# A change to a kernel

A Trainium2 kernel in raw Bass. Each change is traced through the code before it is run; then its result is given, and at the end why.

## The inputs

From the reference program:

~~~python
D_MODEL = 1024
BATCH = 1
SEQ = 256
DEPTH = 2
D_MIX = D_MODEL
N_MIXERS = 4
GROUP_W = D_MIX // N_MIXERS
MLA_HEADS = 4
MLA_V = GROUP_W // MLA_HEADS
MLA_NOPE = MLA_V
MLA_ROPE = MLA_NOPE // 2
MLA_Q_RANK = D_MODEL // 4
MLA_KV_RANK = D_MODEL // 8
ROPE_THETA = 10000.0
MAX_START = 4096
CONV_CH = GROUP_W
CONV_K = 3
GMLP_GROUPS = 4
GMLP_CHUNK = 128
NSA_HEADS = 4
NSA_DH = GROUP_W // NSA_HEADS
CMP_LEN = 32
CMP_STRIDE = 16
CMP_HIDDEN = 4 * NSA_DH
SEL_LEN = 64
N_SELECT = 16
WINDOW = 512
Q_BLOCK = 128
FORCE_SCORE = 1e4
D_FF = 7 * D_MODEL // 2
N_EXPERTS = 8
TOP_K = 2
EPS = 1e-6
NEG = -1e30
IN_SIZES = (MLA_Q_RANK, MLA_KV_RANK, MLA_ROPE,
            CONV_CH, CONV_CH, CONV_CH,
            GROUP_W, GROUP_W,
            NSA_HEADS * NSA_DH,
            NSA_DH, NSA_DH, NSA_DH, NSA_DH, NSA_DH, NSA_DH,
            NSA_HEADS * 3)
D_IN = sum(IN_SIZES)
kernel_name = 'hybrid_mla_conv_gmlp_nsa_moe'
~~~

The reference program's inputs, by name, type and shape:

~~~text
x: float32 [1, 256, 1024]
positions: int32 [1, 256]
attn_norm: float32 [2, 1024]
w_in: float32 [2, 1024, 2348]
mla_q_norm: float32 [2, 256]
mla_w_uq: float32 [2, 256, 384]
mla_kv_norm: float32 [2, 128]
mla_w_ukv: float32 [2, 128, 512]
conv_w: float32 [2, 3, 256]
gmlp_ln: float32 [2, 256]
gmlp_w_s: float32 [2, 4, 128, 128]
gmlp_b_s: float32 [2, 4, 128]
nsa_pe_k: float32 [2, 32, 64]
nsa_w1_k: float32 [2, 2048, 256]
nsa_w2_k: float32 [2, 256, 64]
nsa_pe_v: float32 [2, 32, 64]
nsa_w1_v: float32 [2, 2048, 256]
nsa_w2_v: float32 [2, 256, 64]
group_norm: float32 [2, 4, 256]
w_o: float32 [2, 1024, 1024]
ffn_norm: float32 [2, 1024]
dense_w_gate: float32 [1, 1024, 3584]
dense_w_up: float32 [1, 1024, 3584]
dense_w_down: float32 [1, 3584, 1024]
moe_router: float32 [1, 1024, 8]
moe_w_gate: float32 [1, 8, 1024, 3584]
moe_w_up: float32 [1, 8, 1024, 3584]
moe_w_down: float32 [1, 8, 3584, 1024]
final_norm: float32 [1024]
~~~

## The kernel

This version passes the check below. Parts that the changes do not touch are left out, as marked.

~~~python
from contextlib import ExitStack
import concourse.bass as bass
from concourse import mybir
ALU = mybir.AluOpType
ACT = mybir.ActivationFunctionType
F32 = mybir.dt.float32
F32R = mybir.dt.float32r
I32 = mybir.dt.int32
AX_X = mybir.AxisListType.X
P = 128
EPS = 1e-6
NEG = -1e30
# ... lines 13 to 22 left out
W = 512
RING = 3
PARTS = 3
def hybrid_trunk(nc, x, positions, rope_inv, attn_norm, w_in, mla_q_norm, mla_w_uq, mla_kv_norm, mla_w_ukv,
# ... lines 27 to 29 left out
    _, SEQ, D = x.shape
    L = attn_norm.shape[0]
    NB = SEQ // P
    KT = D // P
    D_IN = w_in.shape[2]
    FF = dense_w_gate.shape[2]
    FS = FF // W
    E = moe_w_gate.shape[1]
# ... lines 38 to 43 left out
    at = [sum(sizes[:i]) for i in range(len(sizes) + 1)]
# ... lines 45 to 50 left out
    ORDER = [(0, 0, 0), (0, 0, 1), (1, 0, 0), (1, 0, 1)]
# ... lines 52 to 54 left out
    PIECES = len(ORDER)
# ... lines 56 to 58 left out
    WIDE = 2 * W
    MOE_CHUNKS = [(c, min(WIDE, FF - c)) for c in range(0, FF, WIDE)]
    MC = len(MOE_CHUNKS)
    M = E * MC
    MOE_ORDER = []
    for m in range(M + 1):
# ... lines 65 to 67 left out
        if m:
            MOE_ORDER += [(2, m - 1, i) for i in range(MOE_CHUNKS[(m - 1) % MC][1] // (W // 2))]
    assert len(MOE_ORDER) == E * PIECES
# ... lines 71 to 78 stand in the diff
        row_at[name] = rows
        rows += n
    assert rows <= P
    with ExitStack() as ctx:
        def sb(name, shape, dt=F32):
            return ctx.enter_context(nc.sbuf_tensor(name, shape, dt))
        def sem(name):
            return ctx.enter_context(nc.semaphore(name))
        bank = [ctx.enter_context(nc.psum_tensor(f"bank{i}", [P, W], F32)) for i in range(8)]
# ... lines 88 to 91 left out
        xs = sb("xs", [P, NB, D])
# ... lines 93 to 105 left out
        iota_s = sb("iota_s", [P, P])
# ... lines 107 to 146 left out
        w8 = sb("w8", [P, E])
# ... lines 148 to 152 left out
        gd = sb("gd", [P, 3, NB])
        rsg = sb("rsg", [P, 3, NB, E])
# ... lines 155 to 160 stand in the diff
        eqm = sb("eqm", [P, E])
        pick = sb("pick", [P, 3 * NB, E])
        col = sb("col", [P, 3 * NB])
        gm = sb("gm", [P, NB, P])
        gg = sb("gg", [P, NB, P])
        ggT = sb("ggT", [P, NB, P])
        keep = sb("keep", [P, NB, E])
        kval = sb("kval", [P, NB, E])
        ksel = sb("ksel", [P, 2, NB, E])
        kgate = sb("kgate", [P, 2, NB])
        krow_f = sb("krow_f", [P, 2, NB])
        krow = sb("krow", [P, 2, NB], mybir.dt.uint32)
        fetched = xT[:, :, :].rearrange("p k t -> p (k t)").rearrange("p (b n) -> p b n", b=NB)
        parked = nc.dram_tensor("parked", [(E - 1) * P, D], F32).ap()
        temporary = ExitStack()
        def tsb(name, shape):
            return temporary.enter_context(nc.sbuf_tensor(name, shape, F32))
        proj = tsb("proj", [P, NB, D_IN])
        gel = tsb("gel", [P, NB, 2 * GW])
# ... lines 180 to 186 left out
        in_h = projecting.enter_context(nc.sbuf_tensor("in_h", [P, 2, KT * W // 2], F32R))
        in_l = projecting.enter_context(nc.sbuf_tensor("in_l", [P, 2, KT * W // 2], F32R))
# ... lines 189 to 205 left out
        part_h = sb("part_h", [P, PARTS, KT * W // 2], F32R)
        part_l = sb("part_l", [P, PARTS, KT * W // 2], F32R)
        xh = sb("xh", [P, KT, SEQ], F32R)
        xl = sb("xl", [P, KT, SEQ], F32R)
# ... lines 210 to 215 stand in the diff
        landed = [sem(f"piece_landed{i}") for i in range(2 * RING)]
        s_hi = sem("high_part_ready")
        s_lo = sem("low_part_ready")
        s_used = sem("piece_used")
# ... lines 220 to 331 left out
        m_sg = sem("moe_silu_ready")
        m_hid = sem("moe_hidden_ready")
        m_hT = sem("moe_hidden_turned")
        m_hTh = sem("moe_hidden_turned_high")
        m_hTl = sem("moe_hidden_turned_low")
        m_gm = sem("moe_slot_matrices_ready")
        m_xep = sem("moe_rows_in_psum")
        m_xe = sem("moe_rows_high")
        m_xl = sem("moe_rows_low")
        m_ggp = sem("moe_gates_turned")
        m_ggT = sem("moe_gates_ready")
        m_ye = sem("moe_out_ready")
        m_ysp = sem("moe_scattered")
        m_add = sem("moe_added")
        m_park = sem("moe_out_parked")
# ... lines 347 to 352 stand in the diff
        def ring_ready(eng, q):
            eng.wait_ge(loaded[q % RING], 16 * (q // RING + 1))
# ... lines 355 to 358 left out
        def piece_ready(eng, f, j):
            eng.wait_ge(landed[j % (2 * RING)], f * (16 * PIECES // (2 * RING)) + 16 * (j // (2 * RING) + 1))
        def past(eng, signal, value):
            if not (isinstance(value, int) and value <= 0):
                eng.wait_ge(signal, value)
        wtile = [ring[:, s, :] for s in range(RING)]
        piece_in = [ring[:, j // 2, (j % 2) * (KT * W // 2):(j % 2 + 1) * (KT * W // 2)] for j in range(2 * RING)]
        def split_schedule(split, silu, product, turned_out):
            for j in range(PIECES + 1):
                if j - PARTS >= 0:
                    part, n, hh = ORDER[j - PARTS]
                    if (part, hh) == (0, 0) and n:
                        turned_out(n - 1)
                    if silu and (part, hh) == (0, 1):
                        silu(n)
                    if product and (part, hh) == (1, 1):
                        product(n)
                if j < PIECES:
                    split(j)
            turned_out(FS - 1)
        AHEAD = ((0, 1), (2,))
        def unless_ahead(f, split):
            def split_rest(j):
                if not (isinstance(f, int) and j in AHEAD[0]):
                    split(j)
            return split_rest
        LAST = M - 1
        def halves(m):
            return MOE_CHUNKS[m % MC][1] // W
        def turn_at(m, half):
# ... lines 389 to 400 stand in the diff
        EARLY = PARTS
# ... lines 402 to 437 left out
        def _(sp):
# ... lines 439 to 455 left out
            def load_mixer(l):
                q = chunk_mix[l]
                for j, (c, n) in enumerate(IN_CHUNKS):
# ... lines 459 to 464 left out
                    if q == 0:
                        sp.dma_start(half_chunk(0, 0, n), src[:, 0:KT // 2, :]).then_inc(s_first, 16)
                        sp.dma_start(half_chunk(0, 1, n), src[:, KT // 2:, :]).then_inc(loaded[0], 16)
# ... lines 468 to 473 left out
                    q += 1
# ... lines 475 to 486 stand in the diff
                    else:
                        src = wd[n * W + hh * W // 2:n * W + (hh + 1) * W // 2, :]
                        k = 2
# ... lines 490 to 512 stand in the diff
            for dst, src in row_loads[1::2]:
                sp.dma_start(dst, src).then_inc(s_rows, 16)
# ... lines 515 to 518 left out
            sp.wait_ge(s_over, 1)
            n_over = sp.value_load(over_i[0:1, 0:1], min_val=0, max_val=MAX_OVER)
# ... lines 521 to 527 stand in the diff
            sp.wait_ge(s_out, 16 * NB)
        @block.gpsimd
        def _(pool):
            pc_n = [0]
            def link(ins):
                pc_n[0] += 1
                ins.then_inc(s_pchain, 1)
                pool.wait_ge(s_pchain, pc_n[0])
# ... lines 536 to 556 left out
            for b in range(NB):
                link(pool.affine_select(out=cmask[:, b, :], in_=cmask[:, b, :], compare_op=ALU.is_ge, fill=NEG,
                                        base=b * P - (CMP_LEN - 1), pattern=[[-CMP_STRIDE, 16]],
                                        channel_multiplier=1))
# ... lines 561 to 566 stand in the diff
                pool.tensor_tensor(dst, src, neghalf[:, 0:n], ALU.pow).then_inc(signal, 1)
            for l in range(L):
# ... lines 569 to 583 left out
                for b in range(NB):
                    pool.wait_ge(s_hms, NB * l + b + 1)
# ... lines 586 to 593 stand in the diff
                past(pool, m_comb, n - NB + 1)
                pool.indirect_dma_start(out=fetched[:, b, :], out_offset=None, in_=parked,
                                        in_offset=bass.IndirectOffsetOnAxis(ap=krow[:, k, b:b + 1], axis=0)
                                        ).then_inc(m_fetch[n], 16)
            pool.wait_ge(s_ms, L + 1)
            root(ms[:, 0:NB], rs[:, 0:NB], NB, s_rs)
        @block.tensor
        def _(pe):
            def mm(o, lhsT, rhs, start, stop):
                return nc.tensor.matmul(o, lhsT, rhs, start=start, stop=stop)
# ... lines 604 to 845 left out
            def output(l):
# ... lines 847 to 863 left out
                for b in range(NB):
                    for j in range(2):
                        for k in (KT - 2, KT - 1):
# ... lines 867 to 873 stand in the diff
                        for k in range(4):
                            last = turn(bank[2 + b if blocks == 2 else 1][:, k * P:(k + 1) * P], hid[:, b, k * P:(k + 1) * P])
# ... lines 876 to 882 stand in the diff
                            past(pe, s_sg, c * FS + n)
                        if (part, hh) == (1, 0):
# ... lines 885 to 955 left out
            def scatter(m):
                pe.wait_ge(s_ye, m + 1)
                for b in range(NB):
                    for half in range(2):
                        last = mm(bank[6 - 2 * b + half][:, :], ggT[:, b, :], ye[:, half * W:(half + 1) * W],
                                  True, True)
                last.then_inc(s_ysp, 1)
            def gather_expert(e, r):
                if e == 0 and r == 0:
# ... lines 965 to 972 stand in the diff
                        last = mm(bank[7 if e else 6 + r][:, k * P:(k + 1) * P], xs[:, b, kk_ * P:(kk_ + 1) * P],
# ... lines 974 to 980 stand in the diff
            def scatter_last(r):
                if r == 0:
                    pe.wait_ge(m_ye, E)
                    pe.wait_ge(m_ggT, 1)
                b, half = divmod(r, 2)
                mm(bank[4 + r][:, :], ggT[:, b, :], ye[:, half * W:(half + 1) * W], True, True).then_inc(m_ysp, 1)
# ... lines 987 to 1007 stand in the diff
                    for half in range(n // W):
                        for k in range(ks):
                            kk_, at_ = i * ks + k, k * n + half * W
                            last = product3(bank[2 * part + half][:, :], xh[:, kk_, cs], xl[:, kk_, cs],
# ... lines 1012 to 1018 stand in the diff
                        for k in range(2):
                            kk_, at_ = 2 * i + k, k * D + side * W
                            hs_ = slice((kk_ % 4) * P, (kk_ % 4 + 1) * P)
                            last = product3(bank[4 + side][:, :], hTh[:, kk_ // 4, hs_], hTl[:, kk_ // 4, hs_],
                                            wh[:, at_:at_ + W], wl[:, at_:at_ + W],
                                            m % MC == 0 and kk_ == 0, m % MC == MC - 1 and kk_ == n // P - 1)
                last.then_inc(s_used, 1)
# ... lines 1026 to 1039 left out
            with pe.Fori(0, MAX_OVER) as i:
                with pe.If(n_over > i):
                    pe.wait_ge(s_ysa, i + 1)
                    gather(i)
# ... lines 1044 to 1050 stand in the diff
            act.wait_ge(s_vz, 1)
            for dst, src in row_loads[0::2]:
                act.dma_start(dst, src).then_inc(s_rows, 16)
            def copy(dst, src, scale=1.0):
                return nc.scalar.activation(dst, src, ACT.Copy, scale=scale)
            sq = [0]
            def square(src, scale, total):
# ... lines 1058 to 1074 left out
            def split(f, j):
                piece_ready(act, f, j)
                past(act, s_used, f * PIECES + (j - PARTS + 1))
                copy(part_h[:, j % PARTS, :], piece_in[j % (2 * RING)]).then_inc(s_hi, 1)
# ... lines 1079 to 1252 left out
                    def ffn(f, blocks, c=0):
                        def silu(n):
                            act.wait_ge(s_used, f * PIECES + (AT[0, n, 1] + 1))
                            past(act, s_hid, c * FS + n)
                            if blocks == 2:
                                act.wait_ge(s_hrs, NB)
                            for b in range(blocks):
                                i = nc.scalar.activation(sg[:, b, :], bank[b][:, :], ACT.Silu,
                                                         scale=rs[:, b:b + 1] if blocks == 2 else 1.0)
                            i.then_inc(s_sg, 1)
                        def turned_out(n):
                            act.wait_ge(s_hT, c * FS + (n + 1))
                            for b in range(blocks):
                                i = copy(hTh[:, b, :], bank[2 + b if blocks == 2 else 1][:, :])
                            i.then_inc(s_hTh, 1)
                        split_schedule(unless_ahead(f, lambda j: split(f, j)), silu, None, turned_out)
# ... lines 1269 to 1273 left out
            def rows_from(m):
                act.wait_ge(s_used, m * PIECES + (E + 2) * PIECES)
                copy(ye[:, 0:W], bank[4][:, :])
                copy(ye[:, W:], bank[5][:, :]).then_inc(s_ye, 1)
# ... lines 1278 to 1283 left out
            def gates_out(n):
                act.wait_ge(s_ggp, n + 1)
# ... lines 1286 to 1295 stand in the diff
                             columns("ffn", KT * (L - 1) + kk_))
                i.then_inc(m_xe, 1)
# ... lines 1298 to 1312 stand in the diff
                act.wait_ge(m_ggp, 1)
                copy(ggT[:, :, :].rearrange("p b t -> p (b t)"), bank[7][:, 0:NB * P]).then_inc(m_ggT, 1)
            rows_high(0, 0)
            rows_high(0, 1)
            for j in range(E * PIECES + 1):
# ... lines 1318 to 1322 left out
                if p in GATHER_AT:
                    rows_high(*GATHER_AT[p])
                if p in GATES_AT and GATES_AT[p] == E - 1:
# ... lines 1326 to 1332 stand in the diff
            n_over = act.value_load(over_i[0:1, 0:1], min_val=0, max_val=MAX_OVER)
# ... lines 1334 to 1339 left out
            act.wait_ge(s_h, 2 * L)
            mean_squares()
        @block.vector
        def _(dve):
            ch = [0]
            def link(ins):
                ch[0] += 1
                ins.then_inc(s_chain, 1)
                dve.wait_ge(s_chain, ch[0])
            def tt(o, a, b, op):
                return nc.vector.tensor_tensor(o, a, b, op)
            def ts(o, a, s1, s2, op0, op1=None):
                if op1 is None:
                    return nc.vector.tensor_scalar(o, a, s1, None, op0)
                return nc.vector.tensor_scalar(o, a, s1, s2, op0, op1)
            dve.wait_ge(s_const, 1)
# ... lines 1356 to 1369 stand in the diff
                j, hh = divmod(p, 2)
                dve.wait_ge(s_inh, 2 * NIN * l + p + 1)
                n, k = IN_CHUNKS[j][1], 0 if p else 2
                tt(half_part(in_l, p, n)[:, k:, :], half_chunk(chunk_mix[l] + j, hh, n)[:, k:, :],
                   half_part(in_h, p, n)[:, k:, :].bitcast(F32), ALU.subtract).then_inc(s_inl, 1)
            def first_low(l):
                dve.wait_ge(s_fh, l + 1)
                tt(first[:, 1, :].rearrange("p (k n) -> p k n", k=2), half_chunk(chunk_mix[l], 0, W)[:, 0:2, :],
                   first[:, 0, :].rearrange("p (k n) -> p k n", k=2).bitcast(F32), ALU.subtract).then_inc(s_fl, 1)
# ... lines 1379 to 1394 left out
            for l in range(L):
# ... lines 1396 to 1591 left out
                else:
                    for k in range(KT):
                        if k % 2 == 0:
                            dve.wait_ge(s_xh, k // 2 + 1)
                        i = nc.vector.scalar_tensor_tensor(
                            out=xl[:, k, :], in0=bank[FFN_BANK[k // 2]][:, (k % 2) * SEQ:(k % 2 + 1) * SEQ],
# ... lines 1598 to 1604 stand in the diff
                            past(dve, s_hT, c * FS + n)
                            for b in range(blocks):
                                if blocks == 2:
                                    i = nc.vector.scalar_tensor_tensor(
                                        out=hid[:, b, :], in0=bank[2 + b][:, :], scalar=rs[:, b:b + 1],
                                        in1=sg[:, b, :], op0=ALU.mult, op1=ALU.mult)
                                else:
                                    i = tt(hid[:, b, :], bank[2 + b][:, :], sg[:, b, :], ALU.mult)
                            i.then_inc(s_hid, 1)
                        def turned_out(n):
                            dve.wait_ge(s_hTh, c * FS + (n + 1))
                            for b in range(blocks):
# ... lines 1617 to 1623 stand in the diff
                    for half in range(2):
                        for b in range(NB):
                            tt(h[:, b, half * W:(half + 1) * W], h[:, b, half * W:(half + 1) * W],
                               bank[4 + 2 * b + half][:, :], ALU.add).then_inc(s_hd, 1)
# ... lines 1628 to 1656 left out
            def slots(n, key, done):
                ts(eqm[:, :], key, cnt[:, 0:1], None, ALU.is_equal).then_inc(s_col, 1)
                dve.wait_ge(s_col, COLS * n + 1)
                tt(pick[:, :, :], rsg[:, :, :, :].rearrange("p k b e -> p (k b) e"),
                   eqm[:, None, :].to_broadcast([P, 3 * NB, E]), ALU.mult).then_inc(s_col, 1)
                ts(cnt[:, 0:1], cnt[:, 0:1], 1.0, None, ALU.add).then_inc(s_col, 1)
                dve.wait_ge(s_col, COLS * n + 3)
                nc.vector.tensor_reduce(col[:, :], pick[:, :, :], AX_X, ALU.add).then_inc(s_col, 1)
                dve.wait_ge(s_col, COLS * n + 4)
                for b in range(NB):
                    ts(gm[:, b, :], iota_s[:, :], col[:, b:b + 1], col[:, NB + b:NB + b + 1],
                       ALU.is_equal, ALU.mult)
                    i = ts(gg[:, b, :], iota_s[:, :], col[:, b:b + 1], col[:, 2 * NB + b:2 * NB + b + 1],
                           ALU.is_equal, ALU.mult)
                i.then_inc(done, 1)
# ... lines 1672 to 1680 left out
            def add(m):
                dve.wait_ge(s_ysp, m + 1)
                for b in range(NB):
                    for half in range(2):
                        i = tt(h[:, b, half * W:(half + 1) * W], h[:, b, half * W:(half + 1) * W],
                               bank[6 - 2 * b + half][:, :], ALU.add)
                i.then_inc(s_yadd, 1)
# ... lines 1688 to 1698 stand in the diff
                        out=xl[:, kk_, cs], in0=bank[7 if e else 6 + r][:, k * P:(k + 1) * P],
                        scalar=columns("ffn", KT * (L - 1) + kk_), in1=xh[:, kk_, cs].bitcast(F32),
                        op0=ALU.mult, op1=ALU.subtract)
                i.then_inc(m_xl, 1)
# ... lines 1703 to 1721 stand in the diff
                link(ts(rt_a[:, :, :], oh[:, 0], 0.0, None, ALU.is_gt))
                for k in range(2):
# ... lines 1724 to 1730 left out
            def add_fetched(n):
# ... lines 1732 to 1734 left out
                nc.vector.scalar_tensor_tensor(out=h[:, b, :], in0=fetched[:, b, :], scalar=kgate[:, k, b:b + 1],
                                               in1=h[:, b, :], op0=ALU.mult, op1=ALU.add).then_inc(m_comb, 1)
            def add_last(r):
                dve.wait_ge(m_ysp, r + 1)
                b, half = divmod(r, 2)
                tt(h[:, b, half * W:(half + 1) * W], h[:, b, half * W:(half + 1) * W],
                   bank[4 + r][:, :], ALU.add).then_inc(m_add, 1)
            experts = iota_s[:, 0:E]
            slots(0, experts, m_gm)
            for j in AHEAD[1]:
# ... lines 1745 to 1751 stand in the diff
            link(tt(okey[:, 0, :], okey[:, 0, :], okey[:, 1, :], ALU.mult))
# ... lines 1753 to 1755 left out
            link(nc.vector.tensor_reduce(over_f[:, 1:], over_e[:, :, :], AX_X, ALU.add))
# ... lines 1757 to 1767 stand in the diff
                if p in FETCH_ADD_AT:
# ... lines 1769 to 1777 stand in the diff
                add_last(r)
            dve.wait_ge(m_add, 4)
# ... lines 1780 to 1786 stand in the diff
            with dve.Fori(0, MAX_OVER) as i:
# ... lines 1788 to 1794 stand in the diff
            for b in range(NB):
# ... lines 1796 to 1818 left out
~~~

## The check

Each version is built for the chip and then run in the instruction-level simulator with its race detector on. The run must end, and the outputs must be finite and agree with the reference within bounds. A version can fail by a data race, a semaphore race, a deadlock, NaN or inf, wrong values, a read of memory that it has not written, or a refusal by the build. The simulator fills memory that was never written with NaN and refuses most reads of bytes that still belong to an earlier tile. The race detector takes semaphore waits and drains, with what follows from them, as order. Queue order serves between TensorE's matmuls and transposes, except in the row-tile case below; on another engine it does not order a compute instruction's write after an earlier compute instruction's read, whatever the distance. It also counts as data races, when nothing orders them, two engines on one PSUM bank and 32-partition quadrant, reads included; two matmuls from different row tiles of one tiling mode into one bank and quadrant; and two Pool instructions in which different Q7 cores both read or both write the same 16 partitions, the cores being counted from each operand's start partition. A wait on an engine's compute instruction covers its earlier compute instructions. Most reads of SBUF or PSUM bytes last written under another tensor's name are refused, padding included.

## Change 1, to the kernel above

~~~diff
--- before.py
+++ after.py
@@ -71,8 +71,23 @@
     MOE_AT = {piece: j for j, piece in enumerate(MOE_ORDER)}
     def last_piece(part, m):
         return MOE_AT[part, m, MOE_CHUNKS[m % MC][1] // (W // 2) - 1]
-    SLOTS = P
+    SLOTS, FEW = P, P // 2
+    NARROW = (False, True, False, True, False, True, False, False)
+    NARROWS = sum(NARROW)
+    RANK_AT = [a for a in range(E) if not NARROW[a]] + [a for a in range(E) if NARROW[a]]
     MAX_OVER = 2 * SEQ // (SLOTS + 1)
+    assert len(NARROW) == E and not NARROW[0] and not NARROW[E - 1] and RANK_AT[0] == 0
+    MOE_NARROW = [NARROW[m // MC] for _, m, _ in MOE_ORDER]
+    WIDE_J = [j for j in range(len(MOE_ORDER)) if not MOE_NARROW[j]]
+    WIDE_N = {j: n for n, j in enumerate(WIDE_J)}
+    assert len(WIDE_J) == (E - NARROWS) * PIECES
+    def turns_before(m, low=False):
+        return sum((1 if NARROW[i // MC] else MOE_CHUNKS[i % MC][1] // W) for i in range(m)
+                   if not (low and NARROW[i // MC]))
+    def rounds_before(a, low=False):
+        return sum((1 if NARROW[i] else 2) for i in range(a) if not (low and NARROW[i]))
+    def parks_before(a):
+        return sum((2 if NARROW[i] else 1) for i in range(a))
     row_at, rows = {}, 0
     for name, n in (("attn", L * KT), ("ffn", L * KT), ("q", L * QR // P), ("kv", L * KVR // P),
                     ("group", L * KT), ("bs", L * 4), ("pe_k", L * 16), ("pe_v", L * 16)):
@@ -155,6 +170,15 @@
         cnt = sb("cnt", [P, 2])
         total = sb("total", [P, E])
         okey = sb("okey", [P, 2, E])
+        rank_key = sb("rank_key", [P, E])
+        rank_at = sb("rank_at", [P, E])
+        rank_cmp = sb("rank_cmp", [P, E, E])
+        rank = sb("rank", [P, E])
+        place = sb("place", [P, E])
+        cap = sb("cap", [P, E])
+        stays = sb("stays", [P, E])
+        order_f = sb("order_f", [P, E])
+        order_i = sb("order_i", [P, E], I32)
         over_e = sb("over_e", [P, MAX_OVER, E])
         over_f = sb("over_f", [P, 1 + MAX_OVER])
         over_i = sb("over_i", [P, 1 + MAX_OVER], I32)
@@ -210,6 +234,8 @@
         hTh = sb("hTh", [P, NB, W], F32R)
         hTl = sb("hTl", [P, NB, W], F32R)
         sg = sb("sg", [P, NB, W])
+        xn = sb("xn", [P, KT, FEW])
+        hTn = sb("hTn", [P, W])
         hid = y[:, 1, :].rearrange("p (s n) -> p s n", s=2)
         ye = y[:, 0, :]
         loaded = [sem(f"ring_loaded{i}") for i in range(RING)]
@@ -347,6 +373,7 @@
         m_row = sem("token_rows_known")
         m_fetch = [sem(f"token_rows_fetched{n}") for n in range(2 * NB)]
         m_comb = sem("token_rows_added")
+        m_ord = sem("expert_order_known")
         def columns(name, i):
             c = row_at[name] + i
             return cols[:, c:c + 1]
@@ -389,12 +416,14 @@
             if m == LAST:
                 return MOE_AT[2, m - 1, 1]
             return MOE_AT[0, m + 1, (0, min(2, 2 * halves(m + 1) - 1))[half]]
-        TURN_AT = {turn_at(m, half): (m, half) for m in range(M) for half in range(halves(m))}
+        TURN_AT = {turn_at(m, half): (m, half) for m in range(M)
+                   for half in range(1 if NARROW[m // MC] else halves(m))}
         GATES_AT = {MOE_AT[0, MC * e + 2, 1]: e for e in range(E)}
         ROWS_KNOWN_AT = MOE_AT[0, 1, 1]
         FETCH_ADD_AT = {MOE_AT[part, MC * (E - 1) + 2, i]: 2 * part + i // 2 for part in (0, 1) for i in (1, 3)}
         GATHER_AT = {at: (e + 1, r) for e in range(E - 1)
-                     for r, at in enumerate((MOE_AT[1, MC * e + 2, 1], MOE_AT[2, MC * e + 1, 1]))}
+                     for r, at in enumerate((MOE_AT[1, MC * e + 2, 1], MOE_AT[2, MC * e + 1, 1]))
+                     if r < (1 if NARROW[e + 1] else 2)}
         SILU_AT = {last_piece(0, m): m for m in range(M)}
         MULT_AT = {last_piece(1, m): m for m in range(M)}
         OUT_AT = {last_piece(2, MC * e + MC - 1): e for e in range(E)}
@@ -475,12 +504,12 @@
                 for c in range(0, D, W):
                     load(q, tiled(q), w_o[l, :, c:c + W].rearrange("(k p) n -> p k n", p=P))
                     q += 1
-            def load_ffn(f, l, wg, wu, wd):
+            def load_ffn(f, l, wg, wu, wd, g=0):
                 for j, (part, n, hh) in enumerate(ORDER):
                     if j < 2 * RING:
                         sp.wait_ge(*reader(MIX * (l + 1) - RING + j // 2))
-                    past(sp, s_hi, f * PIECES + (j - 2 * RING + 1))
-                    past(sp, s_lo, f * PIECES + (j - 2 * RING + 1))
+                    past(sp, s_hi, g * PIECES + (j - 2 * RING + 1))
+                    past(sp, s_lo, g * PIECES + (j - 2 * RING + 1))
                     if part < 2:
                         src = (wg, wu)[part][hh * D // 2:(hh + 1) * D // 2, n * W:(n + 1) * W]
                         k = KT // 2
@@ -490,23 +519,33 @@
                     sp.dma_start(piece_in[j % (2 * RING)].rearrange("p (k n) -> p k n", k=k),
                                  src.rearrange("(k p) n -> p k n", p=P)).then_inc(landed[j % (2 * RING)], 16)
             def load_experts():
+                expert = [0] * E
                 for j, (part, m, i) in enumerate(MOE_ORDER):
-                    e, (c, n) = m // MC, MOE_CHUNKS[m % MC]
+                    a, (c, n) = m // MC, MOE_CHUNKS[m % MC]
+                    if a and (part, m, i) == (0, MC * a, 0):
+                        if a == 1:
+                            sp.wait_ge(m_ord, 1)
+                        expert[a] = sp.value_load(order_i[0:1, a:a + 1], min_val=0, max_val=E - 1)
                     if j < 2 * RING:
                         sp.wait_ge(*reader(MIX * L - RING + j // 2))
-                    sp.wait_ge(s_hi, PIECES + j - 2 * RING + 1)
-                    sp.wait_ge(s_lo, PIECES + j - 2 * RING + 1)
+                    elif MOE_NARROW[j - 2 * RING]:
+                        sp.wait_ge(s_used, PIECES + j - 2 * RING + 1)
+                    else:
+                        sp.wait_ge(s_hi, PIECES + WIDE_N[j - 2 * RING] + 1)
+                        sp.wait_ge(s_lo, PIECES + WIDE_N[j - 2 * RING] + 1)
+                    w = (moe_w_gate, moe_w_up, moe_w_down)[part]
+                    w = w[0, bass.ds(expert[a], 1), :, :].rearrange("o k n -> (o k) n") if a else w[0, 0]
                     if part < 2:
                         k = KT * W // 2 // n
-                        src = (moe_w_gate, moe_w_up)[part][0, e, i * k * P:(i + 1) * k * P, c:c + n]
+                        src = w[i * k * P:(i + 1) * k * P, c:c + n]
                     else:
                         k = 2
-                        src = moe_w_down[0, e, c + i * k * P:c + (i + 1) * k * P, :]
+                        src = w[c + i * k * P:c + (i + 1) * k * P, :]
                     sp.dma_start(piece_in[j % (2 * RING)].rearrange("p (k n) -> p k n", k=k),
                                  src.rearrange("(k p) n -> p k n", p=P)).then_inc(landed[j % (2 * RING)], 16)
-            def load_moe(e, f):
+            def load_moe(e, f, g):
                 load_ffn(f, L - 1, *(w[0, bass.ds(e, 1), :, :].rearrange("o k n -> (o k) n")
-                                     for w in (moe_w_gate, moe_w_up, moe_w_down)))
+                                     for w in (moe_w_gate, moe_w_up, moe_w_down)), g)
             for b in range(NB):
                 sp.dma_start(h[:, b, :], x[0, b * P:(b + 1) * P, :]).then_inc(s_x[b], 16)
             sp.wait_ge(s_vz, 1)
@@ -521,7 +560,7 @@
             with sp.Fori(0, MAX_OVER) as i:
                 with sp.If(n_over > i):
                     e = sp.value_load(over_i[0:1, bass.ds(i + 1, 1)], min_val=0, max_val=E - 1)
-                    load_moe(e, i + (E + 1))
+                    load_moe(e, i + (E + 1), i + (E + 1 - NARROWS))
             for b in range(NB):
                 sp.wait_ge(s_y, 2 * L + b + 1)
                 sp.dma_start(out[0, b * P:(b + 1) * P, :], xs[:, b, :]).then_inc(s_out, 16)
@@ -561,6 +600,8 @@
                 link(pool.affine_select(out=cvalid[:, b:b + 1], in_=cvalid[:, b:b + 1], compare_op=ALU.is_ge,
                                         fill=0.0, base=b * P - (CMP_LEN - 1), pattern=[[0, 1]],
                                         channel_multiplier=1))
+            for r, a in enumerate(RANK_AT):
+                pool.memset(rank_at[:, r:r + 1], float(a))
             pool.tensor_copy(iota_s[:, :], iota_i[:, :]).then_inc(s_const, 1)
             def root(src, dst, n, signal):
                 link(pool.tensor_scalar(src, src, EPS, None, ALU.add))
@@ -586,8 +627,13 @@
                     root(ms[:, b:b + 1], rs[:, b:b + 1], 1, s_hrs)
             for e in range(E - 1):
                 pool.wait_ge(m_ye, e + 1)
-                pool.dma_start(parked[e * P:(e + 1) * P, :], ye).then_inc(m_park, 16)
-            pool.wait_ge(m_park, 16 * (E - 1))
+                if NARROW[e]:
+                    for side in range(2):
+                        pool.dma_start(parked[e * P:e * P + FEW, side * W:(side + 1) * W],
+                                       ye[side * FEW:(side + 1) * FEW, 0:W]).then_inc(m_park, 16)
+                else:
+                    pool.dma_start(parked[e * P:(e + 1) * P, :], ye).then_inc(m_park, 16)
+            pool.wait_ge(m_park, 16 * parks_before(E - 1))
             pool.wait_ge(m_row, 1)
             for n in range(2 * NB):
                 k, b = divmod(n, 2)
@@ -867,7 +913,7 @@
                             i = mm(bank[WO_BANK[b][j]][:, :], xT[:, k, b * P:(b + 1) * P], tiles[j][:, k, :],
                                    False, k == KT - 1)
                         i.then_inc(s_wo, 1)
-            def ffn(f, blocks, c=0):
+            def ffn(f, blocks, c=0, g=0):
                 def turn_hidden(n):
                     pe.wait_ge(s_hid, c * FS + (n + 1))
                     for b in range(blocks):
@@ -876,7 +922,7 @@
                     last.then_inc(s_hT, 1)
                 def piece(j):
                     part, n, hh = ORDER[j]
-                    pe.wait_ge(s_lo, f * PIECES + (j + 1))
+                    pe.wait_ge(s_lo, g * PIECES + (j + 1))
                     wh, wl = part_h[:, j % PARTS, :], part_l[:, j % PARTS, :]
                     if part < 2:
                         if (part, hh) == (0, 0):
@@ -965,8 +1011,17 @@
                     pe.wait_ge(s_xs, 1)
                 if r == 0:
                     pe.wait_ge(m_gm, e + 1)
-                if e:
-                    pe.wait_ge(m_xl, 2 * e + r)
+                if e and r == 0 and NARROW[e - 1]:
+                    pe.wait_ge(m_xe, rounds_before(e))
+                elif e:
+                    pe.wait_ge(m_xl, rounds_before(e, low=True) + r)
+                if NARROW[e]:
+                    for k in range(KT):
+                        for b in range(NB):
+                            last = mm(bank[7][:, k * FEW:(k + 1) * FEW], xs[:, b, k * P:(k + 1) * P],
+                                      gm[:, b, 0:FEW], b == 0, b == NB - 1)
+                    last.then_inc(m_xep, 1)
+                    return
                 for k in range(KT // 2):
                     for b in range(NB):
                         kk_ = KT // 2 * r + k
@@ -974,7 +1029,7 @@
                                   gm[:, b, :], b == 0, b == NB - 1)
                 last.then_inc(m_xep, 1)
             def turn_gates_last():
-                pe.wait_ge(m_xl, 2 * E)
+                pe.wait_ge(m_xl, rounds_before(E, low=True))
                 for b in range(NB):
                     last = turn(bank[7][:, b * P:(b + 1) * P], gg[:, b, :])
                 last.then_inc(m_ggp, 1)
@@ -987,21 +1042,60 @@
             def turn_moe(m, half):
                 if half == 0:
                     pe.wait_ge(m_hid, m + 1)
-                past(pe, m_hTl, sum(halves(i) for i in range(m)) + half)
-                for k in range(4):
+                if half == 0 and m and NARROW[(m - 1) // MC]:
+                    pe.wait_ge(m_hTh, turns_before(m))
+                else:
+                    past(pe, m_hTl, turns_before(m, low=True) + half)
+                for k in range(MOE_CHUNKS[m % MC][1] // (2 * P) if NARROW[m // MC] else 4):
                     last = turn(bank[6][:, k * P:(k + 1) * P], hid[:, half, k * P:(k + 1) * P])
                 last.then_inc(m_hT, 1)
-            def moe_piece(j):
+            def narrow_piece(j):
                 part, m, i = MOE_ORDER[j]
                 e, n = m // MC, MOE_CHUNKS[m % MC][1]
-                cs = slice((e % 2) * P, (e % 2 + 1) * P)
-                pe.wait_ge(s_lo, PIECES + j + 1)
-                wh, wl = part_h[:, j % PARTS, :], part_l[:, j % PARTS, :]
+                wide = n // 2
+                w = piece_in[j % (2 * RING)]
                 if part < 2:
                     ks = KT * W // 2 // n
                     if i == 0 and part == 0:
                         if m % MC == 0:
-                            pe.wait_ge(m_xl, 2 * (e + 1))
+                            pe.wait_ge(m_xe, rounds_before(e + 1))
+                        pe.wait_ge(m_sg, m)
+                    if i == 0 and part == 1:
+                        pe.wait_ge(m_hid, m)
+                    pe.wait_ge(landed[j % (2 * RING)], 16 * ((PIECES + j) // (2 * RING) + 1))
+                    for k in range(ks):
+                        for t in range(2):
+                            kk_, at_ = i * ks + k, k * n + t * wide
+                            last = mm(bank[2 * part][t * FEW:(t + 1) * FEW, 0:wide], xn[:, kk_, :],
+                                      w[:, at_:at_ + wide], kk_ == 0, kk_ == KT - 1)
+                else:
+                    if i == 0:
+                        pe.wait_ge(m_hTh, turns_before(m + 1))
+                    if i == 0 and m % MC == 0:
+                        pe.wait_ge(m_ye, e)
+                    pe.wait_ge(landed[j % (2 * RING)], 16 * ((PIECES + j) // (2 * RING) + 1))
+                    for k in range(2):
+                        for side in range(2):
+                            kk_, at_ = 2 * i + k, k * D + side * W
+                            t, c = divmod(kk_, wide // P)
+                            last = mm(bank[4][side * FEW:(side + 1) * FEW, :],
+                                      hTn[:, c * P + t * FEW:c * P + (t + 1) * FEW], w[:, at_:at_ + W],
+                                      m % MC == 0 and kk_ == 0, m % MC == MC - 1 and kk_ == n // P - 1)
+                last.then_inc(s_used, 1)
+            def moe_piece(j):
+                part, m, i = MOE_ORDER[j]
+                e, n = m // MC, MOE_CHUNKS[m % MC][1]
+                if NARROW[e]:
+                    narrow_piece(j)
+                    return
+                cs = slice((e % 2) * P, (e % 2 + 1) * P)
+                pe.wait_ge(s_lo, PIECES + WIDE_N[j] + 1)
+                wh, wl = part_h[:, WIDE_N[j] % PARTS, :], part_l[:, WIDE_N[j] % PARTS, :]
+                if part < 2:
+                    ks = KT * W // 2 // n
+                    if i == 0 and part == 0:
+                        if m % MC == 0:
+                            pe.wait_ge(m_xl, rounds_before(e + 1, low=True))
                         past(pe, m_sg, m)
                     if i == 0 and part == 1:
                         past(pe, m_hid, m)
@@ -1012,7 +1106,7 @@
                                             wh[:, at_:at_ + W], wl[:, at_:at_ + W], kk_ == 0, kk_ == KT - 1)
                 else:
                     if i % 2 == 0:
-                        pe.wait_ge(m_hTl, sum(halves(c) for c in range(m)) + i // 2 + 1)
+                        pe.wait_ge(m_hTl, turns_before(m, low=True) + i // 2 + 1)
                     if i == 0 and m % MC == 0:
                         past(pe, m_ye, e)
                     for side in range(2):
@@ -1044,7 +1138,7 @@
                     turn_gates(i)
                     pe.wait_ge(s_xl, i + 5)
                     pe.wait_ge(s_ggT, i + 1)
-                    ffn(i + (E + 1), 1, i + 1)
+                    ffn(i + (E + 1), 1, i + 1, i + (E + 1 - NARROWS))
                     scatter(i)
         @block.scalar
         def _(act):
@@ -1286,10 +1380,15 @@
                 copy(ggT[:, :, :].rearrange("p b t -> p (b t)"), bank[3][:, 0:NB * P]).then_inc(s_ggT, 1)
             def split_moe(j):
                 act.wait_ge(landed[j % (2 * RING)], 16 * ((PIECES + j) // (2 * RING) + 1))
-                act.wait_ge(s_used, PIECES + j - PARTS + 1)
-                copy(part_h[:, j % PARTS, :], piece_in[j % (2 * RING)]).then_inc(s_hi, 1)
+                act.wait_ge(s_used, PIECES + WIDE_J[WIDE_N[j] - PARTS] + 1)
+                copy(part_h[:, WIDE_N[j] % PARTS, :], piece_in[j % (2 * RING)]).then_inc(s_hi, 1)
             def rows_high(e, r):
-                act.wait_ge(m_xep, 2 * e + r + 1)
+                act.wait_ge(m_xep, rounds_before(e) + r + 1)
+                if NARROW[e]:
+                    for k in range(KT):
+                        i = copy(xn[:, k, :], bank[7][:, k * FEW:(k + 1) * FEW], columns("ffn", KT * (L - 1) + k))
+                    i.then_inc(m_xe, 1)
+                    return
                 for k in range(KT // 2):
                     kk_ = KT // 2 * r + k
                     i = copy(xh[:, kk_, (e % 2) * P:(e % 2 + 1) * P], bank[7 if e else 6 + r][:, k * P:(k + 1) * P],
@@ -1298,15 +1397,26 @@
             def moe_silu(m):
                 act.wait_ge(s_used, PIECES + last_piece(0, m) + 1)
                 past(act, m_hid, m)
+                if NARROW[m // MC]:
+                    wide = MOE_CHUNKS[m % MC][1] // 2
+                    nc.scalar.activation(sg[:, 0, 0:wide], bank[0][:, 0:wide], ACT.Silu).then_inc(m_sg, 1)
+                    return
                 for half in range(halves(m)):
                     i = nc.scalar.activation(sg[:, half, :], bank[half][:, :], ACT.Silu)
                 i.then_inc(m_sg, 1)
             def moe_turned(m, half):
-                act.wait_ge(m_hT, sum(halves(i) for i in range(m)) + half + 1)
+                act.wait_ge(m_hT, turns_before(m) + half + 1)
+                if NARROW[m // MC]:
+                    wide = MOE_CHUNKS[m % MC][1] // 2
+                    copy(hTn[:, 0:wide], bank[6][:, 0:wide]).then_inc(m_hTh, 1)
+                    return
                 copy(hTh[:, half, :], bank[6][:, :]).then_inc(m_hTh, 1)
             def moe_out(e):
                 act.wait_ge(s_used, PIECES + last_piece(2, MC * e + MC - 1) + 1)
-                past(act, m_park, 16 * e)
+                past(act, m_park, 16 * parks_before(e))
+                if NARROW[e]:
+                    copy(ye[:, 0:W], bank[4][:, :]).then_inc(m_ye, 1)
+                    return
                 copy(ye[:, 0:W], bank[4][:, :])
                 copy(ye[:, W:], bank[5][:, :]).then_inc(m_ye, 1)
             def moe_gates():
@@ -1326,7 +1436,7 @@
                     moe_gates()
                 if p in OUT_AT:
                     moe_out(OUT_AT[p])
-                if EARLY <= j < E * PIECES:
+                if j in WIDE_N and EARLY <= j:
                     split_moe(j)
             moe_out(E - 1)
             act.wait_ge(s_over, 1)
@@ -1356,14 +1466,16 @@
             link(nc.vector.tensor_reduce(fold[:, :], ident[:, :].rearrange("p (c r) -> p r c", c=4)[:, 0:16, :],
                                          AX_X, ALU.add))
             link(ts(w8[:, :], iota_s[:, 0:E], -1.0, float(E), ALU.mult, ALU.add))
+            link(ts(rank_key[:, :], iota_s[:, 0:E], 0.0, float(1 << 16), ALU.is_equal, ALU.mult))
+            link(tt(rank_key[:, :], rank_key[:, :], w8[:, :], ALU.add))
             def scale_rows(l):
                 dve.wait_ge(s_xp, XB * (3 * l + 2))
                 dve.wait_ge(s_hrs, NB * (l + 1))
                 for b in range(NB):
                     i = ts(xs[:, b, :], h[:, b, :], rs[:, b:b + 1], None, ALU.mult)
                 i.then_inc(s_xs, 1)
-            def split(f, j):
-                dve.wait_ge(s_hi, f * PIECES + (j + 1))
+            def split(g, j):
+                dve.wait_ge(s_hi, g * PIECES + (j + 1))
                 tt(part_l[:, j % PARTS, :], piece_in[j % (2 * RING)], part_h[:, j % PARTS, :].bitcast(F32),
                    ALU.subtract).then_inc(s_lo, 1)
             def in_low(l, p):
@@ -1598,7 +1710,7 @@
                             scalar=columns("ffn", k), in1=xh[:, k, :].bitcast(F32),
                             op0=ALU.mult, op1=ALU.subtract)
                         i.then_inc(s_xl if k % 2 else s_xTv, 1)
-                    def ffn(f, blocks, c=0):
+                    def ffn(f, blocks, c=0, g=0):
                         def product(n):
                             dve.wait_ge(s_sg, c * FS + (n + 1))
                             dve.wait_ge(s_used, f * PIECES + (AT[1, n, 1] + 1))
@@ -1617,7 +1729,7 @@
                                 i = tt(hTl[:, b, :], bank[2 + b if blocks == 2 else 1][:, :],
                                        hTh[:, b, :].bitcast(F32), ALU.subtract)
                             i.then_inc(s_hTl, 1)
-                        split_schedule(unless_ahead(f, lambda j: split(f, j)), None, product, turned_out)
+                        split_schedule(unless_ahead(f, lambda j: split(g, j)), None, product, turned_out)
                     ffn(0, 2)
                     first_low(1)
                     dve.wait_ge(s_used, PIECES)
@@ -1688,11 +1800,12 @@
                 dve.wait_ge(s_yadd, m + 1)
                 dve.sem_inc(s_ysa, 1)
             def split_moe(j):
-                dve.wait_ge(s_hi, PIECES + j + 1)
-                tt(part_l[:, j % PARTS, :], piece_in[j % (2 * RING)], part_h[:, j % PARTS, :].bitcast(F32),
+                n = WIDE_N[j]
+                dve.wait_ge(s_hi, PIECES + n + 1)
+                tt(part_l[:, n % PARTS, :], piece_in[j % (2 * RING)], part_h[:, n % PARTS, :].bitcast(F32),
                    ALU.subtract).then_inc(s_lo, 1)
             def moe_rows_low(e, r):
-                dve.wait_ge(m_xe, 2 * e + r + 1)
+                dve.wait_ge(m_xe, rounds_before(e) + r + 1)
                 for k in range(KT // 2):
                     kk_, cs = KT // 2 * r + k, slice((e % 2) * P, (e % 2 + 1) * P)
                     i = nc.vector.scalar_tensor_tensor(
@@ -1703,19 +1816,22 @@
             def moe_product(m):
                 dve.wait_ge(m_sg, m + 1)
                 dve.wait_ge(s_used, PIECES + last_piece(1, m) + 1)
-                past(dve, m_hT, sum(halves(i) for i in range(m)))
+                past(dve, m_hT, turns_before(m))
+                if NARROW[m // MC]:
+                    wide = MOE_CHUNKS[m % MC][1] // 2
+                    tt(hid[:, 0, 0:wide], bank[2][:, 0:wide], sg[:, 0, 0:wide], ALU.mult).then_inc(m_hid, 1)
+                    return
                 for half in range(halves(m)):
                     i = tt(hid[:, half, :], bank[2 + half][:, :], sg[:, half, :], ALU.mult)
                 i.then_inc(m_hid, 1)
             def moe_turned(m, half):
-                dve.wait_ge(m_hTh, sum(halves(i) for i in range(m)) + half + 1)
+                dve.wait_ge(m_hTh, turns_before(m) + half + 1)
                 tt(hTl[:, half, :], bank[6][:, :], hTh[:, half, :].bitcast(F32), ALU.subtract).then_inc(m_hTl, 1)
             def token_rows():
-                ts(kval[:, :, :], rsg[:, 0], float(SLOTS), None, ALU.is_lt)
-                link(nc.vector.memset(keep[:, :, :], 1.0))
-                link(nc.vector.memset(keep[:, :, E - 1:], 0.0))
-                link(tt(keep[:, :, :], keep[:, :, :], kval[:, :, :], ALU.mult))
-                link(ts(kval[:, :, :], iota_s[:, None, 0:E].to_broadcast(wide), float(P), None, ALU.mult))
+                ts(stays[:, :], place[:, :], float(E - 1), None, ALU.is_lt)
+                link(tt(keep[:, :, :], rsg[:, 0], cap[:, None, :].to_broadcast(wide), ALU.is_lt))
+                link(tt(keep[:, :, :], keep[:, :, :], stays[:, None, :].to_broadcast(wide), ALU.mult))
+                link(ts(kval[:, :, :], place[:, None, :].to_broadcast(wide), float(P), None, ALU.mult))
                 link(tt(kval[:, :, :], kval[:, :, :], rsg[:, 0], ALU.add))
                 for k in range(2):
                     tt(ksel[:, k], oh[:, k], keep[:, :, :], ALU.mult)
@@ -1745,7 +1861,24 @@
                 split(1, j)
             moe_rows_low(0, 0)
             moe_rows_low(0, 1)
-            link(ts(okey[:, 0, :], total[:, :], float(SLOTS), None, ALU.is_gt))
+            square = [P, E, E]
+            link(nc.vector.scalar_tensor_tensor(out=rank_key[:, :], in0=total[:, :], scalar=float(E),
+                                                in1=rank_key[:, :], op0=ALU.mult, op1=ALU.add))
+            link(tt(rank_cmp[:, :, :], rank_key[:, None, :].to_broadcast(square),
+                    rank_key[:, :, None].to_broadcast(square), ALU.is_gt))
+            link(nc.vector.tensor_reduce(rank[:, :], rank_cmp[:, :, :], AX_X, ALU.add))
+            link(tt(rank_cmp[:, :, :], rank[:, :, None].to_broadcast(square),
+                    iota_s[:, None, 0:E].to_broadcast(square), ALU.is_equal))
+            link(tt(rank_cmp[:, :, :], rank_cmp[:, :, :], rank_at[:, None, :].to_broadcast(square), ALU.mult))
+            link(nc.vector.tensor_reduce(place[:, :], rank_cmp[:, :, :], AX_X, ALU.add))
+            link(tt(rank_cmp[:, :, :], place[:, None, :].to_broadcast(square),
+                    iota_s[:, 0:E, None].to_broadcast(square), ALU.is_equal))
+            link(tt(rank_cmp[:, :, :], rank_cmp[:, :, :], iota_s[:, None, 0:E].to_broadcast(square), ALU.mult))
+            link(nc.vector.tensor_reduce(order_f[:, :], rank_cmp[:, :, :], AX_X, ALU.add))
+            nc.vector.tensor_copy(order_i[:, :], order_f[:, :]).then_inc(m_ord, 1)
+            link(ts(cap[:, :], rank[:, :], float(E - NARROWS), float(FEW - SLOTS), ALU.is_ge, ALU.mult))
+            link(ts(cap[:, :], cap[:, :], float(SLOTS), None, ALU.add))
+            link(tt(okey[:, 0, :], total[:, :], cap[:, :], ALU.is_gt))
             link(nc.vector.tensor_tensor_scan(okey[:, 1, :], ones[:, 0:E], okey[:, 0, :], 0.0,
                                               ALU.mult, ALU.add))
             link(nc.vector.tensor_reduce(over_f[:, 0:1], okey[:, 1, :], AX_X, ALU.max))
@@ -1757,11 +1890,11 @@
             nc.vector.tensor_copy(over_i[:, :], over_f[:, :]).then_inc(s_over, 1)
             for j in range(E * PIECES + 1):
                 p = j - PARTS
-                if p in TURN_AT:
+                if p in TURN_AT and not MOE_NARROW[p]:
                     moe_turned(*TURN_AT[p])
                 if p in MULT_AT:
                     moe_product(MULT_AT[p])
-                if p in GATHER_AT:
+                if p in GATHER_AT and not NARROW[GATHER_AT[p][0]]:
                     moe_rows_low(*GATHER_AT[p])
                 if p == ROWS_KNOWN_AT:
                     token_rows()
@@ -1769,9 +1902,9 @@
                     add_fetched(FETCH_ADD_AT[p])
                 if p in GATES_AT and GATES_AT[p] < E - 1:
                     e = GATES_AT[p]
-                    dve.wait_ge(m_xep, 2 * e + 2)
-                    slots(e + 1, experts, m_gm)
-                if EARLY <= j < E * PIECES:
+                    dve.wait_ge(m_xep, rounds_before(e + 1))
+                    slots(e + 1, place[:, :], m_gm)
+                if j in WIDE_N and EARLY <= j:
                     split_moe(j)
             dve.wait_ge(m_comb, 2 * NB)
             for r in range(4):
@@ -1780,7 +1913,7 @@
             dve.sem_inc(s_ysa, 1)
             dve.wait_ge(m_ggp, 1)
             dve.wait_ge(s_col, COLS * E)
-            link(ts(rsg[:, 0], rsg[:, 0], -float(SLOTS), None, ALU.add))
+            link(tt(rsg[:, 0], rsg[:, 0], cap[:, None, :].to_broadcast(wide), ALU.subtract))
             link(nc.vector.memset(cnt[:, :], 1.0))
             dve.wait_ge(s_over, 1)
             n_over = dve.value_load(over_i[0:1, 0:1], min_val=0, max_val=MAX_OVER)
@@ -1788,7 +1921,7 @@
                 with dve.If(n_over > i):
                     slots(i + E, okey[:, 0, :], s_gm)
                     rows_low(i)
-                    ffn(i + (E + 1), 1, i + 1)
+                    ffn(i + (E + 1), 1, i + 1, i + (E + 1 - NARROWS))
                     add(i)
             dve.sem_inc(s_h, 1)
             dve.wait_ge(s_rs, L + 1)
~~~

### Trace

1. The hunks, in the diff's order.
 - Constants: FEW=64, NARROW true at places 1, 3, 5, RANK_AT=[0,2,4,6,7,1,3,5], WIDE_J/WIDE_N, and three counting helpers.
 - New SBUF tensors: rank_*, place, cap, stays, order_f, order_i, xn, hTn. New semaphore m_ord.
 - TURN_AT gives each chunk of a narrow place one entry, and GATHER_AT gives each narrow place one.
 - SP: load_ffn takes g; load_experts picks weights at run time and changes its ring waits.
 - Pool: rank_at memsets, and two parking DMAs per narrow place.
 - PE: narrow gather, turn and pieces. ACT and DVE: narrow branches and new counts.
 - DVE: ranking, capacity, token rows and overflow base.

2. Sizes. FF=3584 gives MOE_CHUNKS of 1024, 1024, 1024, 512, so MC=4, M=32, PIECES=42. There are 5 wide places, so len(WIDE_J)=210. The asserts hold.

3. Does the ranking yield a permutation? rank_key = total*8 + (8-e), plus 65536 for e=0. A total of 1 spans 9..16 and 2 spans 17..24, so no ties, and all values are exact in fp32. `rank_cmp[:, e, e']` is key[e']>key[e]; its sum is the rank. Then place[e]=RANK_AT[rank[e]], and order[a] sums e where place[e]==a. Expert 0 has rank 0 and place 0, which matches the earlier `slots(0, experts, m_gm)`. Each dependent operation is linked. The memsets of rank_at precede the Pool copy that raises s_const, which DVE waits on.

4. Capacity. cap is 128, or 64 for ranks 5..7. Can more than MAX_OVER=3 experts overflow? One narrow overflow needs every rank from 1 to 5 at 65 or more. Three narrow plus one wide needs 129+6*65=519>512. Two wide and two narrow need 258+2*65+2*65=518. Three wide and one narrow need 387+65+65=517. Four wide need 516. At most three overflow. Each remainder fits 128 slots: a wide one is at most 256-128. The base `rsg - cap` agrees.

5. SP. `a == 1` waits m_ord before value_load at piece j=8+12+12+8=40. DVE raises m_ord before its piece loop, with no need of piece 40, so there is no cycle. expert[a] is loaded at (0,4a,0), and down pieces of a-1 still use expert[a-1]. The dynamic slice has the form load_moe already has.

6. Ring release. For j<6 the s_hi/s_lo waits vanish; only `reader(MIX*L - RING + j//2)` remains. Can the dense FFN's splits still be reading? The layer-1 mixer chunk was loaded over that slot after the dense pieces, and its reader follows. Its load's own wait is in left-out lines, but that overwrite already needed the dense pieces released, so the dropped waits were implied. For j≥6 after a narrow piece, s_used ≥ 42+j-5 is exactly piece j-6 used. After a wide one, s_hi and s_lo ≥ 42+WIDE_N[j-6]+1. The landed wait is made by PE for narrow and by ACT for wide, and each precedes the next increment through those waits.

7. Split buffers. ACT at wide n waits s_used for WIDE_J[n-3]; n=3 gives 43, as before. On crossing a narrow run the older wide piece is long done. DVE waits s_hi 42+n+1, PE s_lo 42+n+1. At the end s_hi = 42+210 = 252 = 6*42, and overflow has g=i+6; s_used is 9*42, f=i+9. ACT's split uses only s_used and landed, which count all pieces. 210 is divisible by 3, so the slot phase holds.

8. Gather. Place 1 writes bank 7 in 8 groups of 64 columns, 512 in all; each group finishes before the next start clears bits. It waits m_xl ≥ 2. ACT waits m_xep ≥ rounds_before(1)+1=3 and copies xn. Place 2 round 0 waits m_xe ≥ 3, round 1 waits m_xl ≥ 3. Place 7 needs m_xl ≥ 8, since place 6 is wide and rounds_before(7,low)=8. turn_gates_last needs 10. Can xn be overwritten while place 1 reads it? Gather 3 runs on PE after all gate and up pieces of place 1, and m_xep covers those. Rewriting gm waits m_xep ≥ rounds_before(e+1), so every reader is done.

9. Narrow gate and up. The output `bank[2*part][t*64:(t+1)*64, 0:wide]` has K=128, M=64, N≤512. The two start partitions are 0 and 64, legal column tiles. By the Trainium skill's PSUM page a start matmul clears only the quadrants it writes, so t=1 does not disturb t=0. There is one row tile, so no row-tile conflict. Operands xn and the ring are plain fp32 (piece_in is used without bitcast in the subtraction; the ring's declaration is left out).

10. Turn and down. hid partitions are (t, slot). The turn gives hTn[p, c*128+t*64+slot], hidden column t*wide+c*128+p. divmod(kk_, wide//P) selects this: for n=512, kk_=3 gives t=1, c=1. Bank 4 halves hold the two output sides, each started at kk_=0 of the first chunk and stopped at kk_=3 of the last. The m_ye ≥ e wait frees bank 4.

11. Bank 6 and the turned buffers. m=4 narrow after wide m=3: m_hTl ≥ 7. m=5 waits m_hTh ≥ turns_before(5)=8. m=8 (wide after narrow): m_hTh ≥ 11, then half 1 waits m_hTl ≥ 8, its own first half. hTn(m) is overwritten after turn m, which PE issues after the down pieces of m-1; the m_hT wait covers them. DVE skips narrow turns, and its earlier hTh reads are covered by the wide down pieces' m_hTl waits.

12. hid and sg. The product waits m_hT ≥ turns_before(m), and silu waits m_hid ≥ m. Bank 0 waits m_sg, bank 2 m_hid. These are the same for both kinds.

13. Parking. The narrow DMAs copy ye[side*64.., 0:512] to rows e*128..+63, columns side*512. parks_before(7)=4+6=10, so Pool waits 160. ACT waits 16*parks_before(e) before overwriting ye. Could a fetch read unwritten rows 64..127 of a narrow place? keep requires rsg<cap, and kval is place*128+rsg. Unkept tokens should select row 0 with gate 0, though that reduction's lines are left out. place 7 is excluded by stays.

14. Name clash: `wide` in moe_product is local; token_rows and the overflow line use the enclosing shape, which the removed line also used. stays is unlinked, but the following link waits on a later DVE instruction, which covers it.

15. Progress. ACT and DVE lag by three pieces, and the ring holds six. Narrow piece j needs landed j, thus piece j-6 split or used; the signals for that come from loop steps already passed. No cycle appears.

16. The new tensors take 4.5 KiB: xn and hTn 2 KiB each, rank_cmp 256 B, small rows. The total cannot be formed from the printed lines. xn and hTn are written in full over what is read.

17. Weighing. No fault was found. The riskiest new access is PE reading piece_in directly while SP reloads it, closed by `sp.wait_ge(s_used, PIECES + j - 2 * RING + 1)`. The remaining doubt lies in space and in SP's registers for the seven expert indices. The forecast is that the version passes.

Verdict before the run: it passes the check (chance of passing: 82 in 100).

### Result

The version deadlocked.

~~~text
DeadlockException: Deadlock detected!
simulate(): machine quiescent with 43 timeline(s) still parked — deadlock:
  core 0 I-10422: parked on SemWait { wait: SyncWait { sync_type: semaphore, id: 111, ant_name: Some("piece_used"), wait_mode: sem_ge_imm, wait_value: Some(92), wait_reg: None }, receive_overhead_ns: 8 }
  core 0 I-12392: parked on SemWait { wait: SyncWait { sync_type: semaphore, id: 225, ant_name: Some("moe_silu_ready"), wait_mode: sem_ge_imm, wait_value: Some(6), wait_reg: None }, receive_overhead_ns: 11 }
  core 0 I-2392: parked on SemWait { wait: SyncWait { sync_type: semaphore, id: 236, ant_name: Some("moe_out_ready"), wait_mode: sem_ge_imm, wait_value: Some(1), wait_reg: None }, receive_overhead_ns: 8 }
  core 0 I-432: parked on SemWait { wait: SyncWait { sync_type: semaphore, id: 111, ant_name: Some("piece_used"), wait_mode: sem_ge_imm, wait_value: Some(93), wait_reg: None }, receive_overhead_ns: 0 }
  core 0 I-5541: parked on SemWait { wait: SyncWait { sync_type: semaphore, id: 229, ant_name: Some("moe_hidden_turned_low"), wait_mode: sem_ge_imm, wait_value: Some(7), wait_reg: None }, receive_overhead_ns: 29 }
[cut]
~~~

## Trying a fix

PE waits for `moe_hidden_turned_low` 7, likely at down piece 48. By the printed counts, turns 0 to 2 give six increments and turn 3 the seventh. `turn_at(3, 0)` is piece 40, the first gate piece of chunk 4, in narrow place 1. DVE's new `if p in TURN_AT and not MOE_NARROW[p]` tests that piece instead of the turned chunk, so it skips `moe_turned(3, 0)`. Then ACT's `moe_out(0)` waits for `piece_used` 42+49+1=92, SP's piece 56 for 93, DVE's `moe_product(5)` for `moe_silu_ready` 6, and Pool for `moe_out_ready` 1. The message is cut after these five. The same slip runs narrow turns 7, 15 and 23 at wide pieces. The test must use `TURN_AT[p][0] // MC`, which cures both directions; the `GATHER_AT` test already uses the gathered place.

~~~diff
--- before.py
+++ after.py
@@ -1891,5 +1891,5 @@
             for j in range(E * PIECES + 1):
                 p = j - PARTS
-                if p in TURN_AT and not MOE_NARROW[p]:
+                if p in TURN_AT and not NARROW[TURN_AT[p][0] // MC]:
                     moe_turned(*TURN_AT[p])
                 if p in MULT_AT:
~~~

DVE now makes the low part of turn 3, and of the last turn of each other wide place, and skips every narrow turn. Its increments then match `turns_before(m, low=True)`: 7 before chunk 4, still 7 before chunk 8, and 8 after that chunk's first half. No space or semaphore is added. The narrow places beyond this stop have not yet run to their end, so a hidden race or wrong row is the remaining risk; the printed waits show none. Chance of passing: 83 in 100.

The patched version passed the check.

The run confirms that the changed guard cures the deadlock; it was not made on a chip. Nothing of the change is given up, and DVE's seventh increment is restored, with no wait added. Among the wide places' turns, the old guard skipped only 3, 11 and 19; the turns of places 6 and 7 fall at wide pieces. "likely at down piece 48" guessed at left-out PE lines.

## Why change 1 failed

The deciding rule comes from the code: a wait needs an increment that some engine issues. Before the change, `if p in TURN_AT:` on DVE had no second test, so each scheduled turn gave its increment, whichever place its piece lay in. A chip would hang too; the Trainium skill's page on hangs lists unsatisfiable semaphore waits as a cause.

The trace in hindsight. Step 11 went wrong. It stated "DVE skips narrow turns" and wrote "m=4 narrow after wide m=3: m_hTl ≥ 7" without counting who raises the seventh. It took `MOE_NARROW[p]` to speak of the turned chunk, while `MOE_NARROW = [NARROW[m // MC] for _, m, _ in MOE_ORDER]` goes by the piece's own chunk.

Step 15 judged progress by looking for a cycle in the ring's waits and did not test the m_hTl count. Turn 3's increment is never issued, so finding no cycle in the ring's waits did not show progress. Step 1 listed for DVE new counts, narrow branches, ranking, capacity, token rows and overflow base, but not the changed guard. Step 17's "No fault was found" follows from these. The recounted overflow sums of step 4 and the waits of step 8 hold. The patched version passed, so no second fault showed.

To carry over. When a change filters a scheduled action by a per-piece flag, check whether the flag describes the piece at which the action is issued or the item it acts on, and count the increments across each boundary between the two kinds in both directions.
